# A change to a kernel

A Trainium2 kernel in Tile. Each change is traced through the code before it is run; then its result is given, and at the end why.

## The inputs

From the reference program:

~~~python
D_MODEL = 1024
BATCH = 1
SEQ = 512
DEPTH = 1
RMS_EPS = 1e-6
NEG_INF = -1e30
S5_WIDTH = D_MODEL // 2
S5_GROUP = 16
S5_GROUPS = S5_WIDTH // S5_GROUP
S5_STATE = 64
N_Q_HEADS = 16
N_KV_HEADS = 4
HEAD_DIM = 64
Q_PER_KV = N_Q_HEADS // N_KV_HEADS
WINDOW = 128
ATTN_BLOCK = 128
N_BUCKETS = 32
MAX_DISTANCE = 128
PEER_HEADS = 8
PEER_KEY_DIM = 128
N_SUB_KEYS = 128
N_EXPERTS = N_SUB_KEYS * N_SUB_KEYS
PEER_TOPK = 16
PEER_TOKEN_BLOCK = 128
Q_WIDTH = N_Q_HEADS * HEAD_DIM
KV_WIDTH = N_KV_HEADS * HEAD_DIM
GATE_WIDTH = 2 * D_MODEL
IN_WIDTH = S5_WIDTH + Q_WIDTH + 2 * KV_WIDTH + GATE_WIDTH
DEPTH_2 = 2
A_HEADS = 4
A_QK_DIM = 64
A_V_DIM = 2 * A_QK_DIM
B_Q_HEADS = 8
B_KV_HEADS = 2
B_HEAD_DIM = 64
BAND_BLOCK = 128
C_HEADS = 4
C_Q_RANK = 384
C_KV_RANK = 256
C_NOPE_DIM = 128
C_ROPE_DIM = 64
C_V_DIM = 128
ROPE_THETA = 10000.0
Q_BLOCK = 128
MIX_WIDTH = 512
N_BRANCH = 3
D_FF = 2816
EPS = 1e-6
NEG_INF_2 = -1e30
A_QK_COLS = A_HEADS * 2 * A_QK_DIM
def setup_inputs(seed=0):
    out = dict(first_inputs(seed))
    for name, value in second_inputs(seed + 1).items():
        if name != "x":
            out[name + "_2"] = value
    return out
def setup_inputs(seed=0):
    import zlib
    import numpy as np
    out = dict(_drawn_inputs(seed))
    spreads = {}
    factors = {'ln1_g': 7.16,
     'b_gate': 8.0,
     's5_lambda_re': 8.0,
     's5_log_step': 2.674,
     's5_b_re': 3.605,
     's5_b_im': 3.636,
     's5_c_re': 3.603,
     's5_c_im': 3.57,
     'q_norm_g': 8.0,
     'k_norm_g': 8.0,
     'rel_bias_table': 5.329,
     'attn_sinks': 8.0,
     'ln2_g': 8.0,
     'peer_w_query': 2.982,
     'peer_sub_keys': 2.987,
     'peer_u': 3.305,
     'peer_v': 2.954,
     'b_gate_2': 8.0,
     'b_sinks_2': 25.291,
     'c_q_norm_2': 8.0,
     'c_kv_norm_2': 8.0,
     'a_subln_2': 4.993,
     'ffn2_norm_2': 4.389}
    for name, (base, spread) in spreads.items():
        noise = np.random.default_rng([zlib.crc32(name.encode()), seed]).standard_normal(out[name].shape)
        drawn = base * np.exp(spread * noise) if base else spread * noise
        out[name] = __import__('jax').numpy.asarray(drawn.astype(out[name].dtype))
    for name, factor in factors.items():
        out[name] = (out[name] * factor).astype(out[name].dtype)
    return out
~~~

## The kernel

This version passes the check below. Parts that the changes do not touch are left out, as marked.

~~~python
# ... lines 1 to 5 stand in the diff
from concourse import mybir
from concourse.masks import make_identity
F32 = mybir.dt.float32
F32R = mybir.dt.float32r
U32 = mybir.dt.uint32
AF = mybir.ActivationFunctionType
ALU = mybir.AluOpType
AX = mybir.AxisListType
PSUM = bass.MemoryType.PSUM
DRAM = bass.MemoryType.DRAM
P = 128
D = 1024
S = 512
ND = D // P
NT = S // P
EPS = 1e-6
FT = 22
NEG = -1e30
MAGIC = 12582912.0
def bc(ap, shape):
    return ap.to_broadcast(shape)
class Mat:
    def __init__(self, k, ap, on_pool=None, pool=None, bufs=None):
        if isinstance(on_pool, int):
# ... lines 30 to 53 stand in the diff
    WH = 2
    def __init__(self, ctx, tc, A, cols):
        self.ctx, self.tc, self.nc, self.A = ctx, tc, tc.nc, A
        self.n = 0
        nc = self.nc
        self.const = ctx.enter_context(tc.tile_pool(name="const", bufs=1, reuse_waits="tile"))
        self.stream = ctx.enter_context(tc.tile_pool(name="stream", bufs=2))
        self.ps = ctx.enter_context(tc.tile_pool(name="ps", bufs=2, space=PSUM))
        self.xT = self.const.tile([P, ND, S], F32, name="xT")
        self.ident = self.const.tile([P, P], F32, name="ident")
        make_identity(nc, self.ident)
        self.ones = self.const.tile([P, P], F32, name="ones")
# ... lines 66 to 75 left out
    def col(self, name, i=0, n=1):
        o = self.off[name] + i
        return self.colt[:, o:o + n]
    def bank(self, tag, bufs):
        return self.ps.tile([P, S], F32, tag=tag, bufs=bufs, name=f"{tag}{self.uid()}")
# ... lines 81 to 84 left out
    def tr(self):
        return self.bank("tr", 2)
    def pv(self):
        return self.bank("pv", 1)
    def t(self, pool, shape, tag, bufs=None, dt=F32):
        return pool.tile(shape, dt, tag=tag, bufs=bufs, name=f"{tag}_{self.uid()}")
# ... lines 91 to 93 left out
        nc.vector.tensor_tensor(lo, src, hi.bitcast(F32), op=ALU.subtract)
    def split_g(self, hi, lo, src, g):
        nc = self.nc
        nc.scalar.activation(hi, src, AF.Copy, scale=g)
        nc.vector.scalar_tensor_tensor(lo, src, g, hi.bitcast(F32), op0=ALU.mult, op1=ALU.subtract)
    def proj(self, w, u0, xs, ps=None, first=True, last=True):
        nc = self.nc
        if ps is None:
            ps = self.mm()
        n = len(xs)
        for k, (xh, xl) in enumerate(xs):
            wh, wl = w.unit(u0 + k)
            nc.tensor.matmul(ps, wh, xh, start=(first and k == 0), stop=False)
            nc.tensor.matmul(ps, wh, xl, start=False, stop=False)
            nc.tensor.matmul(ps, wl, xh, start=False, stop=(last and k == n - 1))
        return ps
    def rstd(self, pool, ss, n, dim, tag, bufs=2):
        nc = self.nc
        v = self.t(pool, [P, n], tag + "v", 2)
        nc.vector.tensor_scalar(v, ss, 1.0 / dim, EPS, op0=ALU.mult, op1=ALU.add)
        r = self.t(pool, [P, n], tag, bufs)
        nc.gpsimd.tensor_tensor(r, v, bc(self.mhalf, [P, n]), op=ALU.pow)
        return r
    def col_to_row(self, rcol, dst=None):
        nc = self.nc
        ps = self.tr()
        for tt in range(NT):
            nc.tensor.transpose(ps[:, tt * P:(tt + 1) * P], bc(rcol[:, tt:tt + 1], [P, P]), self.ident)
# ... lines 122 to 153 stand in the diff
        for tt in range(NT):
            nc.tensor.transpose(ps[:, tt * P:(tt + 1) * P], src[:, tt * P:(tt + 1) * P], self.ident)
        v = self.t(pool, [P, NT, P], tag, bufs)
        nc.scalar.copy(v, ps.rearrange("p (a b) -> p a b", a=NT))
        return v
    def stack_q(self, pool, src, g=None, tag="qs", bufs=4):
        nc = self.nc
        out = []
        for b in range(2):
            a, o = slice(64 * b, 64 * b + 64), slice(64 - 64 * b, 128 - 64 * b)
            q = self.t(pool, [P, S], tag, bufs, F32R)
            if g is None:
                nc.scalar.copy(q[a], src[a])
                nc.vector.tensor_tensor(q[o], src[a], q[a].bitcast(F32), op=ALU.subtract)
            else:
                nc.scalar.activation(q[a], src[a], AF.Copy, scale=g[a])
                nc.vector.scalar_tensor_tensor(q[o], src[a], g[a], q[a].bitcast(F32), op0=ALU.mult,
                                               op1=ALU.subtract)
            out.append(q)
        return out
    def stack_k1(self, pool, src, b, tag="ks", bufs=4):
# ... lines 175 to 179 left out
        nc.scalar.copy(kh[a], src[a])
        nc.scalar.copy(kh[o], src[a])
# ... lines 182 to 192 stand in the diff
                pa = self.proj(w13, 16 * f, xs)
                a = self.t(pool, [P, S], "a", 2)
                nc.vector.tensor_tensor(a, pa, rbc, op=ALU.mult)
                nc.scalar.activation(a, a, AF.Silu)
                pg = self.proj(w13, 16 * f + 8, xs)
                g = self.t(pool, [P, S], "g", 2)
                nc.vector.tensor_tensor(g, pg, rbc, op=ALU.mult)
# ... lines 200 to 208 stand in the diff
        T = self.t(pool, [P, S], tag, bufs)
        nc.vector.tensor_tensor(T, pz, rbc, op=ALU.mult)
        nc.scalar.activation(T, T, AF.Tanh, bias=bcol, scale=0.5)
        return T
    def half_cols(self, pool, name, n):
# ... lines 214 to 230 stand in the diff
        self.dist = pool.tile([P, W], F32, name="dist")
        nc.gpsimd.iota(self.dist, pattern=[[1, W]], base=-384, channel_multiplier=-1,
# ... lines 233 to 241 stand in the diff
        self.nc.vector.tensor_tensor_reduce(out=e, in0=ps, in1=bias, scale=1.0, scalar=-3.0e38, op0=ALU.add,
                                            op1=ALU.max, accum_out=m)
    def transpose_rows(self, p, nb, pt, c0):
        nc = self.nc
        ps = self.tr()
# ... lines 247 to 249 left out
    def pv_mm(self, ps, v, kbs, pt, cols=slice(0, P)):
        nc = self.nc
# ... lines 252 to 258 stand in the diff
            for d in range(ND):
# ... lines 260 to 289 stand in the diff
        for i in range(2):
            nc.vector.tensor_tensor(pr[:64, i:i + 1], self.col(f"a_lambda_{l}", 2 * i)[:64],
                                    self.col(f"a_lambda_{l}", 2 * i + 1)[:64], op=ALU.mult)
        pl = self.tr()
        nc.tensor.matmul(pl[:, :2], self.ones[:64], pr[:64], start=True, stop=True)
# ... lines 295 to 301 left out
        nc.vector.tensor_tensor(nlam, ee[:, 1:2], ee[:, 0:1], op=ALU.subtract)
# ... lines 303 to 308 stand in the diff
            nc.scalar.mul(bias, self.dist, -8.0 * slope)
            q = self.stack_q(pool, proj_in(3 * h))
            kf = proj_in(3 * h + 1)
            k = [self.stack_k1(pool, kf, b) for b in range(2)]
            v = self.to_tokens(pool, proj_in(3 * h + 2), "vt", 2)
            po = self.pv()
            for qp in range(2):
                pt = self.t(pool, [P, NT, 2 * P], "pt", 2)
                for qi in range(2):
# ... lines 318 to 321 left out
                    for i in range(2):
# ... lines 323 to 328 left out
                        es.append(e)
# ... lines 330 to 334 left out
                    nc.vector.tensor_tensor(c[:, 1:2], c[:, 1:2], nlam, op=ALU.mult)
# ... lines 336 to 341 stand in the diff
            ss = self.sumsq(pool, [o], "e", 6)
            r = self.rstd(pool, ss, NT, P, "ro")
# ... lines 344 to 359 stand in the diff
            hs = slice(2 * hp, 2 * hp + 2)
            for n in range(NT):
                lo, hi = max(n - 1, 0), min(n + 1, NT - 1)
                nb = hi - lo + 1
                K = nb * P
                d0 = (lo - n + 1) * P
                pt = self.t(pool, [P, NT, 2 * P], "pt", 2)
# ... lines 367 to 370 left out
                for j in range(2):
# ... lines 372 to 377 left out
                    es.append(e)
# ... lines 379 to 385 left out
                nc.vector.reciprocal(c, c)
# ... lines 387 to 398 stand in the diff
        def latent(m0, n, gname, tag):
            hi = self.t(pool, [P, n, S], tag + "h", 1, F32R)
            lo = self.t(pool, [P, n, S], tag + "l", 1, F32R)
            fs = []
            for i in range(n):
                f = proj_in(m0 + i)
                self.split_g(hi[:, i], lo[:, i], f, self.col(gname, i))
                fs.append(f)
            r = self.rstd(pool, self.sumsq(pool, fs, "e", 6), NT, n * P, "r" + tag)
            rb = self.t(pool, [P, S], "rb" + tag, 1)
            self.col_to_row(r, rb)
            return [(hi[:, i], lo[:, i]) for i in range(n)], rb
        cq, rq = latent(18, 3, f"c_q_norm_{l}", "cq")
        ckv, rkv = latent(21, 2, f"c_kv_norm_{l}", "ckv")
        ps = self.proj(w_in, 8 * 23, xs)
        csk = self.t(pool, [P, S], "csr", 1)
        nc.vector.tensor_tensor(csk, self.cs, rbc, op=ALU.mult)
# ... lines 416 to 423 left out
        def part(w, u, xx, r):
            ps = self.proj(w, u, xx)
            f = self.t(pool, [P, S], "tf", 3)
            nc.vector.tensor_tensor(f, ps, r, op=ALU.mult)
            return f
        def two(f, tag):
            a = self.t(pool, [P, S], tag, 4, F32R)
# ... lines 431 to 436 stand in the diff
            kn = two(part(w_ukv, 4 * h, ckv, rkv), "ks")
            v = self.to_tokens(pool, part(w_ukv, 4 * h + 2, ckv, rkv), "vt", 2)
            po = self.pv()
            for q2 in range(2):
                pt = self.t(pool, [P, NT, 2 * P], "pt", 2)
                for qi in range(2):
# ... lines 443 to 446 left out
                    for i, (a, b) in enumerate(pairs):
# ... lines 448 to 451 left out
                    nc.vector.tensor_reduce(m, ps, axis=AX.X, op=ALU.max)
                    nc.vector.tensor_scalar(m, m, -scale, None, op0=ALU.mult)
                    nc.scalar.activation(e, ps, AF.Exp, bias=m, scale=scale, accum_out=c)
# ... lines 455 to 471 stand in the diff
    def s5_params(self, pool):
        nc = self.nc
        N = 16
        def small(tag, n=N):
            return self.t(pool, [P, n], tag, 1)
        tt = nc.vector.tensor_tensor
        two = small("two")
        nc.vector.memset(two, 2.0)
        lr, li, ls = self.col("s5_lambda_re", 0, N), self.col("s5_lambda_im", 0, N), self.col("s5_log_step", 0, N)
        L = math.log2(math.e)
        Lh = math.floor(L * 2048) / 2048
        xh = self.t(pool, [P, N], "lsh", 1, F32R)
        xl = self.t(pool, [P, N], "lsl", 1, F32R)
        self.split(xh, xl, ls)
        y1, y2, p1, step = small("y1"), small("y2"), small("p1"), small("step")
        nc.vector.tensor_scalar(y1, xh.bitcast(F32), Lh, None, op0=ALU.mult)
        nc.vector.tensor_scalar(y2, xh.bitcast(F32), L - Lh, None, op0=ALU.mult)
        nc.vector.scalar_tensor_tensor(y2, xl.bitcast(F32), L, y2, op0=ALU.mult, op1=ALU.add)
        nc.gpsimd.tensor_tensor(p1, two, y1, op=ALU.pow)
        nc.gpsimd.tensor_tensor(step, two, y2, op=ALU.pow)
        tt(step, step, p1, op=ALU.mult)
        mag = small("mag")
        tt(mag, lr, step, op=ALU.mult)
# ... lines 495 to 497 left out
        tt(phi, li, step, op=ALU.mult)
# ... lines 499 to 514 left out
        tt(cn, cn, cn, op=ALU.mult)
# ... lines 516 to 521 left out
        tt(den, lr, lr, op=ALU.mult)
        tt(u, li, li, op=ALU.mult)
        tt(den, den, u, op=ALU.add)
        nc.vector.reciprocal(den, den)
        cr, ci = small("cr"), small("ci")
        tt(u, ar, lr, op=ALU.mult)
        tt(v, ai, li, op=ALU.mult)
        tt(cr, u, v, op=ALU.add)
        tt(u, ai, lr, op=ALU.mult)
        tt(v, ar, li, op=ALU.mult)
        tt(ci, u, v, op=ALU.subtract)
        tt(cr, cr, den, op=ALU.mult)
        tt(ci, ci, den, op=ALU.mult)
        br = self.t(pool, [P, N, 16], "s5br", 1)
# ... lines 536 to 542 left out
        tt(bbr, br, crb, op=ALU.mult)
        tt(tmp, bi, cib, op=ALU.mult)
        tt(bbr, bbr, tmp, op=ALU.subtract)
        tt(bbi, bi, crb, op=ALU.mult)
        tt(tmp, br, cib, op=ALU.mult)
        tt(bbi, bbi, tmp, op=ALU.add)
# ... lines 549 to 559 left out
    def s5_quarter(self, pool, a, par, u, y):
        nc = self.nc
        mag, sn, cn, src, ex = par
        tt = nc.vector.tensor_tensor
# ... lines 564 to 577 left out
        co = self.t(pool, [P, 4, S], "cos", 1)
        si = self.t(pool, [P, 4, S], "sin", 1)
# ... lines 580 to 604 left out
        py = self.pv()
        for q in range(4):
            C, Z = co[:, q], si[:, q]
# ... lines 608 to 622 left out
            hr, hi, t3, t4 = (self.t(pool, [P, S], n, 2) for n in ("hr", "hi", "t1", "t2"))
# ... lines 624 to 635 left out
    def bias_scratch(self, pool, dpool):
        nc = self.nc
        tab = self.t(pool, [32, 16], "rtab", 1)
        oh = self.t(pool, [32, P], "roh", 1)
        nc.sync.dma_start(tab, self.A["rel_bias_table"])
        nc.sync.dma_start(oh, self.A["t5_onehot"])
        ps = self.tr()
# ... lines 643 to 651 left out
    def first(self):
        tc, nc, A = self.tc, self.nc, self.A
        with tc.tile_pool(name="b1", bufs=1, reuse_waits="tile") as pool, tc.tile_pool(name="b1d", bufs=1, space=DRAM) as dpool:
            w_in = Mat(self, A["w_in"], 2)
            T1 = self.xT
            T2 = self.t(pool, [P, ND, S], "T2", 1)
            qr = self.t(pool, [P, ND, S], "qr", 1)
# ... lines 659 to 669 stand in the diff
                for i in range(4):
                    lin(i, u[:, i])
                par = self.s5_params(pa)
# ... lines 673 to 679 left out
                def gates(n):
                    nonlocal m
                    for _ in range(n):
# ... lines 683 to 688 left out
                        else:
                            i = m - 16
                            T = (T1 if i < 8 else T2)[:, i % 8]
                            nc.vector.tensor_tensor(T, self.proj(w_in, 8 * m, xs), rbc, op=ALU.mult)
                            nc.scalar.activation(T, T, AF.Tanh, bias=hb[:, i:i + 1], scale=0.5)
                        m += 1
                        if 4 < m <= 12 and m % 2 == 0:
                            rq.append(self.head_ss(pool, [qr[:, m - 6], qr[:, m - 5]], "rq", 4))
                        if m == 14:
                            rk.append(self.head_ss(pool, [kr[:, 0], kr[:, 1]], "rk", 1))
                for a in range(4):
                    self.s5_quarter(pa, a, par, u[:, a], u[:, a])
                    gates(7)
            mix = T1
            with tc.tile_pool(name="b1b", bufs=1, reuse_waits="tile") as pb:
# ... lines 704 to 715 stand in the diff
        ys = [(yh[:, i], yl[:, i]) for i in range(4)]
        for i in range(4):
            pb = self.proj(w, 8 * i, ys)
            b = self.t(pool, [P, S], "gb", 2)
            nc.scalar.activation(b, pb, AF.Tanh, scale=0.5)
            pa = self.proj(w, 8 * i + 4, ys)
            nc.vector.scalar_tensor_tensor(b, b, 1.0, pa, op0=ALU.add, op1=ALU.mult)
# ... lines 723 to 725 left out
        for m in range(ND):
            ps = self.proj(wb, 4 * m, gs)
            nc.vector.scalar_tensor_tensor(mix[:, m], mix[:, m], 1.0, ps, op0=ALU.add, op1=ALU.mult)
    def head_ss(self, pool, tiles, tag, bufs):
        nc = self.nc
        n = len(tiles)
# ... lines 732 to 738 stand in the diff
                                 start=True, stop=True)
        r = self.rstd(pool, ps[:, :NT * 2 * n], NT * 2 * n, 64, tag, bufs)
        return r.rearrange("p (t h) -> p t h", t=NT)
    def attention1(self, pool, qr, kr, vr, rep, rq, rk):
        tc, nc, A = self.tc, self.nc, self.A
        gq = self.t(pool, [P, 1], "gq", 1)
        nc.vector.tensor_scalar(gq, self.col("q_norm_g"), 0.125, None, op0=ALU.mult)
        nsink = self.t(pool, [P, 16], "nsink", 1)
        nc.vector.tensor_scalar(nsink, self.col("attn_sinks", 0, 16), -1.0, None, op0=ALU.mult)
# ... lines 748 to 759 left out
        for kh in range(4):
# ... lines 761 to 768 left out
            for n in range(NT):
# ... lines 770 to 772 left out
                W = nb * P
# ... lines 774 to 803 left out
                for b in range(nb):
                    pt = self.tr()
# ... lines 806 to 809 left out
                    pts.append(ph)
                po = self.pv()
                for b in range(nb):
                    nc.tensor.matmul(po[:64], V[kh // 2][:, k0 // P + b, c], pts[b], start=(b == 0), stop=(b == nb - 1))
                v = po[:64].rearrange("p (i b q) -> p i b q", i=2, b=2)
                for b in range(2):
# ... lines 816 to 823 stand in the diff
        wb = Mat(self, self.A["w_attn_branch"], 2)
        for m in range(ND):
            ps = self.proj(wb, 8 * m, asp)
            nc.vector.scalar_tensor_tensor(T2[:, m], T2[:, m], 1.0, ps, op0=ALU.add, op1=ALU.mult)
            nc.gpsimd.tensor_tensor(mix[:, m], mix[:, m], T2[:, m], op=ALU.add)
    def peer(self):
        tc, nc, A = self.tc, self.nc, self.A
        NE, E0, EARLY, C = 128, 36, 96, 64
        with tc.tile_pool(name="ped", bufs=1, space=DRAM) as dpool, tc.tile_pool(name="peu", bufs=1, reuse_waits="tile") as pool:
            G = dpool.tile([S // C, P, NE, C], F32, name="gates")
# ... lines 834 to 840 stand in the diff
                while done < min(n, EARLY):
                    h = self.t(pool, [P, S], "He", 3)
                    nc.scalar.copy(h, self.proj(wu, 8 * done, xs))
                    nc.sync.dma_start(H[done], h)
                    done += 1
            with tc.tile_pool(name="pet", bufs=1, reuse_waits="tile") as pt:
                ids = self.route(pt, Mat(self, A["peer_w_query"]), xs, rbc, lambda f: early(int(E0 * f)))
                with tc.tile_pool(name="gb", bufs=1, reuse_waits="tile") as pg:
                    for c in range(S // C):
# ... lines 850 to 856 stand in the diff
                            g = self.t(pv, [P, S // C, 4, C], "G", 2)
                            nc.sync.dma_start(g, G.rearrange("c p j t -> p c j t")[:, :, j:j + 4])
                        h = self.t(pv, [P, S], "H", 8)
                        if j < EARLY:
                            nc.sync.dma_start(h, H[j])
                            nc.vector.tensor_tensor(h, h, rbc, op=ALU.mult)
                        else:
                            nc.vector.tensor_tensor(h, self.proj(wu, 8 * j, xs), rbc, op=ALU.mult)
# ... lines 865 to 867 left out
                        wh = self.t(pv, [P, S], "Wh", 11, F32R)
# ... lines 869 to 877 stand in the diff
        NH, KK = 8, 16
# ... lines 879 to 887 left out
        with tc.tile_pool(name="rt", bufs=1, reuse_waits="tile") as pk:
# ... lines 889 to 915 left out
    def topk(self, pool, q, sk, iota, tt, i1T, i2T, gT):
        nc = self.nc
        tt_ = nc.vector.tensor_tensor
        NH, KK = 8, 16
        s = self.t(pool, [P, 2 * NH, P], "ts", 2)
        for hp in range(NH // 2):
# ... lines 922 to 952 left out
        N = NH * KK
# ... lines 954 to 970 left out
        for i, p in enumerate((p1, p2)):
            oh = self.t(pool, [P, N, KK], "sel", 1)
# ... lines 973 to 983 left out
        nc.vector.tensor_reduce(sm, g, axis=AX.X, op=ALU.add)
        nc.vector.reciprocal(sm, sm)
        tt_(g, g, bc(sm.unsqueeze(2), [P, NH, KK]), op=ALU.mult)
        ps = self.tr()
        for i, x in enumerate((res[0], res[1], g.rearrange("p a b -> p (a b)"))):
            nc.tensor.transpose(ps[:, i * P:(i + 1) * P], x, self.ident)
        for i, dst in enumerate((i1T, i2T, gT)):
# ... lines 991 to 1001 stand in the diff
    dist = np.arange(P)
    large = 16 + (np.log(np.maximum(dist, 1) / 16.0) / math.log(8.0) * 16).astype(np.int64)
    b = np.where(dist < 16, dist, np.minimum(large, 31))
    oh = (np.arange(32)[:, None] == b[None, :]).astype(np.float32)
    return _c(oh[:, ::-1])
def _rope():
# ... lines 1008 to 1010 left out
    c, s = np.cos(ang).T, np.sin(ang).T
    return _c(np.concatenate([c, c, -s, s], 0).astype(np.float32))
# ... lines 1013 to 1027 left out
def _uq_cols():
    cols = []
    for h in range(4):
        pe = 192 * h + 128 + np.arange(64)
        cols += [192 * h + np.arange(128), pe, np.roll(pe, 32)]
    return np.concatenate(cols)
def prepare(i):
    i = {k: np.asarray(v) for k, v in i.items()}
    A, cols, off = {}, [], {}
# ... lines 1037 to 1053 left out
        A[n] = _c(i[n][0].reshape(16, P, 16).transpose(1, 0, 2))
    for n in ("s5_c_re", "s5_c_im"):
        A[n] = _c(i[n][0].transpose(0, 2, 1).reshape(16, P, 16).transpose(1, 0, 2))
# ... lines 1057 to 1059 left out
        A[n] = _blocks(i[n][0])
# ... lines 1061 to 1067 left out
    for l in range(2):
        for w in ("ffn1", "ffn2"):
            addc(f"{w}_norm_{l}", _col(i[f"{w}_norm_2"][l]))
            A[f"{w}_w13_{l}"] = _blocks(i[f"{w}_w13_2"][l][:, inter])
            A[f"{w}_w2_{l}"] = _blocks(i[f"{w}_w2_2"][l])
        addc(f"mix_norm_{l}", _col(i["mix_norm_2"][l]))
        addc(f"b_gate_{l}", _col(i["b_gate_2"][l]))
        al = i["a_lambda_2"][l].T
        addc(f"a_lambda_{l}", np.concatenate([al, al], 0))
        addc(f"a_subln_{l}", _col(i["a_subln_2"][l]))
        addc(f"b_sinks_{l}", np.tile(i["b_sinks_2"][l][None], (P, 1)))
        addc(f"c_q_norm_{l}", _col(i["c_q_norm_2"][l]))
# ... lines 1080 to 1087 stand in the diff
    return A, off
def build(tc, A, off):
    with ExitStack() as ctx:
        k = Kern(ctx, tc, A, off)
        k.first()
        k.peer()
# ... lines 1094 to 1102 stand in the diff
    from concourse.bass_utils import run_bass_kernel_spmd
    arrays, off = prepare(inputs)
    nc = bacc.Bacc("TRN2", target_bir_lowering=False, num_devices=1)
    A = {n: nc.dram_tensor(n, a.shape, mybir.dt.from_np(a.dtype), kind="ExternalInput").ap() for n, a in arrays.items()}
    A["outT"] = nc.dram_tensor("outT", (ND, P, S), F32, kind="ExternalOutput").ap()
# ... lines 1108 to 1110 left out
    out = np.asarray(r.results[0]["outT"]).reshape(D, S)
    return _c(out.T)[None]
~~~

## The check

Each version is built for the chip and then run in the instruction-level simulator with its race detector on. The run must end, and the outputs must be finite and agree with the reference within bounds. A version can fail by a data race, a semaphore race, a deadlock, NaN or inf, wrong values, a read of memory that it has not written, or a refusal by the build. The simulator fills memory that was never written with NaN and refuses most reads of bytes that still belong to an earlier tile. Tile gives a tile its slot at its first write; tiles of one tag take their slots in the order in which the code first writes them, while other ready work may be reordered; a deadlock over slots is found when the kernel is built. The race detector takes semaphore waits and drains, with what follows from them, as order. Queue order serves between TensorE's matmuls and transposes, except in the row-tile case below; on another engine it does not order a compute instruction's write after an earlier compute instruction's read, whatever the distance. It also counts as data races, when nothing orders them, two engines on one PSUM bank and 32-partition quadrant, reads included; two matmuls from different row tiles of one tiling mode into one bank and quadrant; and two Pool instructions in which different Q7 cores both read or both write the same 16 partitions, the cores being counted from each operand's start partition. A wait on an engine's compute instruction covers its earlier compute instructions. Most reads of SBUF or PSUM bytes last written under another tensor's name are refused, padding included.

## Change 1, to the kernel above

~~~diff
--- before.py
+++ after.py
@@ -1,5 +1,5 @@
 import math
-from contextlib import ExitStack
+from contextlib import ExitStack, suppress
 import numpy as np
 import concourse.bass as bass
 import concourse.tile as tile
@@ -30,24 +30,26 @@
             n = on_pool
             on_pool = lambda c: c % n != 0
         self.k, self.ap, self.cur, self.on_pool = k, ap, {}, on_pool or (lambda c: False)
+        self.per = ap.shape[2] // P
         self.pool, (self.wr, self.wh) = pool or k.stream, bufs or (k.WR, k.WH)
     def unit(self, u):
-        c = u // 8
+        c = u // self.per
         if c not in self.cur:
             k, nc = self.k, self.k.nc
             if len(self.cur) > 1:
                 self.cur.pop(min(self.cur))
             n = k.uid()
-            raw = self.pool.tile([P, 1024], F32, tag="wr", bufs=self.wr, name=f"wr{n}")
+            w = self.per * P
+            raw = self.pool.tile([P, 1024], F32, tag="wr", bufs=self.wr, name=f"wr{n}")[:, :w]
             nc.sync.dma_start(raw, self.ap[c])
-            hi = self.pool.tile([P, 1024], F32R, tag="wh", bufs=self.wh, name=f"wh{n}")
+            hi = self.pool.tile([P, 1024], F32R, tag="wh", bufs=self.wh, name=f"wh{n}")[:, :w]
             nc.scalar.copy(hi, raw)
-            lo = self.pool.tile([P, 1024], F32R, tag="wl", bufs=self.wh, name=f"wl{n}")
+            lo = self.pool.tile([P, 1024], F32R, tag="wl", bufs=self.wh, name=f"wl{n}")[:, :w]
             eng = nc.gpsimd if self.on_pool(c) else nc.vector
             eng.tensor_tensor(lo, raw, hi.bitcast(F32), op=ALU.subtract)
             self.cur[c] = (hi, lo)
         hi, lo = self.cur[c]
-        j = u % 8
+        j = u % self.per
         return hi[:, j * P:(j + 1) * P], lo[:, j * P:(j + 1) * P]
 class Kern:
     WR = 3
@@ -122,32 +124,46 @@
         if dst is not None:
             nc.scalar.copy(dst, ps)
         return ps
-    def sumsq(self, pool, xs, tag, bufs=2, into=None):
-        nc = self.nc
-        n = len(xs)
+    def sum_rows(self, ps, q):
+        for tt in range(NT):
+            self.nc.tensor.matmul(ps[:, tt:tt + 1], q[:, tt * P:(tt + 1) * P], self.ones[:, 0:1], start=True, stop=True)
+    def sumsq(self, pool, xs, tag, bufs=2):
+        nc = self.nc
         ps = self.tr()
-        v = ps[:, :NT * n].rearrange("p (t k) -> p t k", t=NT)
-        for k, x in enumerate(xs):
-            q = into[k] if into else self.t(pool, [P, S], tag, bufs)
+        acc = None
+        for x in xs:
+            q = self.t(pool, [P, S], tag, bufs)
             nc.scalar.activation(q, x, AF.Square)
-            for tt in range(NT):
-                nc.tensor.matmul(v[:, tt, k:k + 1], q[:, tt * P:(tt + 1) * P], self.ones[:, 0:1],
-                                 start=True, stop=True)
-        if n == 1:
-            return ps[:, :NT]
-        r = self.t(pool, [P, NT], "ssq", 2)
-        nc.vector.tensor_reduce(r, v, axis=AX.X, op=ALU.add)
-        return r
-    def norm(self, pool, gname, tag="sq", bufs=2, into=None):
-        xh = self.t(pool, [P, ND, S], "xh", 1, F32R)
-        xl = self.t(pool, [P, ND, S], "xl", 1, F32R)
-        for d in range(ND):
-            self.split_g(xh[:, d], xl[:, d], self.xT[:, d], self.col(gname, d))
-        ss = self.sumsq(pool, [self.xT[:, d] for d in range(ND)], tag, bufs, into)
-        r = self.rstd(pool, ss, NT, D, "rn")
-        rbc = self.t(pool, [P, S], "rbc", 1)
+            if acc is not None:
+                nc.vector.tensor_tensor(q, q, acc, op=ALU.add)
+            acc = q
+        self.sum_rows(ps, acc)
+        return ps[:, :NT]
+    def xparts(self):
+        return [self.t(self.const, [P, ND, S], n, 1, F32R) for n in ("xh", "xl")]
+    def norm_start(self, gname):
+        self.ng = gname
+        self.acc = self.t(self.const, [P, S], "rbc", 1)
+        if gname != "final_norm":
+            self.xh, self.xl = self.xparts()
+    def norm_tile(self, d):
+        nc = self.nc
+        x = self.xT[:, d]
+        if self.ng != "final_norm":
+            self.split_g(self.xh[:, d], self.xl[:, d], x, self.col(self.ng, d))
+        if d == 0:
+            nc.scalar.activation(self.acc, x, AF.Square)
+        else:
+            q = self.t(self.const, [P, S], "sq", 2)
+            nc.scalar.activation(q, x, AF.Square)
+            nc.vector.tensor_tensor(self.acc, self.acc, q, op=ALU.add)
+    def norm_end(self):
+        ss = self.tr()
+        self.sum_rows(ss, self.acc)
+        r = self.rstd(self.const, ss[:, :NT], NT, D, "rn")
+        rbc = self.t(self.const, [P, S], "rbc", 1)
         self.col_to_row(r, rbc)
-        return [(xh[:, d], xl[:, d]) for d in range(ND)], rbc
+        return [(self.xh[:, d], self.xl[:, d]) for d in range(ND)], rbc
     def to_tokens(self, pool, src, tag, bufs):
         nc = self.nc
         ps = self.tr()
@@ -182,11 +198,10 @@
         nc.vector.tensor_tensor(kl[a], src[a], kh[a].bitcast(F32), op=ALU.subtract)
         nc.vector.tensor_tensor(kl[o], src[a], kh[a].bitcast(F32), op=ALU.subtract)
         return kh, kl
-    def swiglu(self, l, w):
+    def swiglu(self, l, w, xs, rbc, after):
         tc, nc, A = self.tc, self.nc, self.A
         w13, w2 = Mat(self, A[f"{w}_w13_{l}"]), Mat(self, A[f"{w}_w2_{l}"])
         with tc.tile_pool(name=f"ffn{l}{w}", bufs=1, reuse_waits="tile") as pool:
-            xs, rbc = self.norm(pool, f"{w}_norm_{l}")
             hh = self.t(pool, [P, FT, S], "hh", 1, F32R)
             hl = self.t(pool, [P, FT, S], "hl", 1, F32R)
             for f in range(FT):
@@ -200,9 +215,11 @@
                 nc.vector.tensor_tensor(g, a, g, op=ALU.mult)
                 self.split(hh[:, f], hl[:, f], g)
             hs = [(hh[:, f], hl[:, f]) for f in range(FT)]
+            self.norm_start(after)
             for d in range(ND):
                 po = self.proj(w2, FT * d, hs)
                 nc.vector.scalar_tensor_tensor(self.xT[:, d], po, 0.5, self.xT[:, d], op0=ALU.mult, op1=ALU.add)
+                self.norm_tile(d)
     def gate(self, w, m, xs, rbc, bcol, pool, tag, bufs):
         nc = self.nc
         pz = self.proj(w, 8 * m, xs)
@@ -214,17 +231,18 @@
         h = self.t(pool, [P, n], "hb" + name, 1)
         self.nc.vector.tensor_scalar(h, self.col(name, 0, n), 0.5, None, op0=ALU.mult)
         return h
-    def out_proj(self, pool, w, mix, xd):
-        nc = self.nc
-        mh = self.t(pool, [P, ND, S], "xh", 1, F32R)
-        ml = self.t(pool, [P, ND, S], "xl", 1, F32R)
+    def out_proj(self, pool, w, mix, xd, after):
+        nc = self.nc
+        mh, ml = (self.t(pool, [P, ND, S], n, 1, F32R) for n in ("yh", "yl"))
         for d in range(ND):
             self.split(mh[:, d], ml[:, d], mix[:, d])
             nc.sync.dma_start(self.xT[:, d], xd[d])
         ms = [(mh[:, d], ml[:, d]) for d in range(ND)]
+        self.norm_start(after)
         for d in range(ND):
             po = self.proj(w, 8 * d, ms)
             nc.vector.scalar_tensor_tensor(self.xT[:, d], po, 0.5, self.xT[:, d], op0=ALU.mult, op1=ALU.add)
+            self.norm_tile(d)
     def consts2(self, pool):
         nc = self.nc
         W = 896
@@ -233,9 +251,9 @@
                        allow_small_or_imprecise_dtypes=True)
         nc.scalar.activation(self.dist, self.dist, AF.Abs)
         self.distb = pool.tile([P, 384], F32, name="distb")
-        far = pool.tile([P, 384], F32, name="far")
-        nc.vector.tensor_scalar(far, self.dist[:, 256:640], 128.5, 1e30, op0=ALU.is_gt, op1=ALU.mult)
-        nc.vector.tensor_tensor(self.distb, self.dist[:, 256:640], far, op=ALU.add)
+        near = self.dist[:, 256:640]
+        nc.vector.tensor_scalar(self.distb, near, 128.5, 1e30, op0=ALU.is_gt, op1=ALU.mult)
+        nc.vector.tensor_tensor(self.distb, self.distb, near, op=ALU.add)
         self.cs = pool.tile([P, S], F32, name="cs")
         nc.sync.dma_start(self.cs, self.A["cs"])
     def biased(self, e, ps, bias, m):
@@ -252,7 +270,7 @@
         n = len(kbs)
         for i, kb in enumerate(kbs):
             nc.tensor.matmul(ps, v[:, kb, cols], pt[:, i], start=(i == 0), stop=(i == n - 1))
-    def mixer2(self, l):
+    def mixer2(self, l, xs, rbc):
         tc, nc, A = self.tc, self.nc, self.A
         with tc.tile_pool(name=f"mix{l}", bufs=1, reuse_waits="tile") as pool, tc.tile_pool(name=f"mixd{l}", bufs=1, space=DRAM) as dpool:
             xd = dpool.tile([ND, P, S], F32, name=f"xd{l}")
@@ -260,30 +278,41 @@
                 nc.sync.dma_start(xd[d], self.xT[:, d])
             w_in, w_gate = Mat(self, A[f"w_in_{l}"], 3), Mat(self, A[f"w_gate_{l}"], 3)
             w_br, w_out = Mat(self, A[f"w_branch_{l}"], 2), Mat(self, A[f"w_out_{l}"])
-            xs, rbc = self.norm(pool, f"mix_norm_{l}", "e", 6)
             mix = self.xT
             hb = self.half_cols(pool, f"b_gate_{l}", 24)
-            def proj_in(m):
-                ps = self.proj(w_in, 8 * m, xs)
-                t = self.t(pool, [P, S], "tf", 3)
-                nc.vector.tensor_tensor(t, ps, rbc, op=ALU.mult)
-                return t
-            for br, f in enumerate((self.branch_a, self.branch_b, self.branch_c)):
-                oh = self.t(pool, [P, 4, S], "oh", 1, F32R)
-                ol = self.t(pool, [P, 4, S], "ol", 1, F32R)
-                f(l, pool, proj_in, w_in, xs, rbc, oh, ol)
-                osp = [(oh[:, j], ol[:, j]) for j in range(4)]
-                T = [self.gate(w_gate, 8 * br + m, xs, rbc, hb[:, 8 * br + m:8 * br + m + 1], pool, "T", 8)
-                     for m in range(ND)]
-                for m in range(ND):
-                    pp = self.proj(w_br, 32 * br + 4 * m, osp)
-                    if br == 0:
-                        nc.vector.scalar_tensor_tensor(mix[:, m], T[m], 1.0, pp, op0=ALU.add, op1=ALU.mult)
-                    else:
-                        nc.vector.scalar_tensor_tensor(T[m], T[m], 1.0, pp, op0=ALU.add, op1=ALU.mult)
-                        nc.gpsimd.tensor_tensor(mix[:, m], mix[:, m], T[m], op=ALU.add)
-            self.out_proj(pool, w_out, mix, xd)
-    def branch_a(self, l, pool, proj_in, w_in, xs, rbc, oh, ol):
+            with tc.tile_pool(name=f"att{l}", bufs=1, reuse_waits="tile") as pa:
+                def proj_in(m):
+                    ps = self.proj(w_in, 8 * m, xs)
+                    t = self.t(pa, [P, S], "tf", 3)
+                    nc.vector.tensor_tensor(t, ps, rbc, op=ALU.mult)
+                    return t
+                steps = [f(l, pa, proj_in, w_in, xs, rbc) for f in (self.branch_a, self.branch_b, self.branch_c)]
+                next(steps[0])
+                for br in range(3):
+                    oh = self.t(pool, [P, 4, S], "oh", 1, F32R)
+                    ol = self.t(pool, [P, 4, S], "ol", 1, F32R)
+                    T = []
+                    def fill():
+                        n = 8 * br + len(T)
+                        if len(T) < ND:
+                            T.append(self.gate(w_gate, n, xs, rbc, hb[:, n:n + 1], pool, "T", 8))
+                    with suppress(StopIteration):
+                        steps[br].send((oh, ol, fill))
+                    while len(T) < ND:
+                        fill()
+                    if br < 2:
+                        next(steps[br + 1])
+                    osp = [(oh[:, j], ol[:, j]) for j in range(4)]
+                    for m in range(ND):
+                        pp = self.proj(w_br, 32 * br + 4 * m, osp)
+                        if br == 0:
+                            nc.vector.scalar_tensor_tensor(mix[:, m], T[m], 1.0, pp, op0=ALU.add, op1=ALU.mult)
+                        else:
+                            nc.vector.scalar_tensor_tensor(T[m], T[m], 1.0, pp, op0=ALU.add, op1=ALU.mult)
+                            nc.gpsimd.tensor_tensor(mix[:, m], mix[:, m], T[m], op=ALU.add)
+            with tc.tile_pool(name=f"mixo{l}", bufs=1, reuse_waits="tile") as po:
+                self.out_proj(po, w_out, mix, xd, f"ffn2_norm_{l}")
+    def branch_a(self, l, pool, proj_in, w_in, xs, rbc):
         nc = self.nc
         lam_init = 0.8 - 0.6 * math.exp(-0.3 * l)
         pr = self.t(pool, [P, 2], "lp", 1)
@@ -303,6 +332,7 @@
         nc.vector.tensor_scalar(nlam, nlam, -lam_init, None, op0=ALU.add)
         gs = self.t(pool, [P, 1], "gs", 1)
         nc.vector.tensor_scalar(gs, self.col(f"a_subln_{l}"), 1.0 - lam_init, None, op0=ALU.mult)
+        oh, ol, fill = yield
         for h in range(4):
             slope = 2.0 ** (-8.0 * (h + 1) / 4)
             bias = self.t(pool, [P, 896], "bias", 2)
@@ -336,6 +366,7 @@
                     nc.scalar.activation(es[1], es[1], AF.Copy, scale=c[:, 1:2])
                     nc.vector.scalar_tensor_tensor(es[0], es[0], c[:, 0:1], es[1], op0=ALU.mult, op1=ALU.add)
                     self.transpose_rows(es[0], NT, pt, qi * P)
+                fill()
                 self.pv_mm(po[:, 256 * qp:256 * qp + 256], v, range(NT), pt)
             o = self.t(pool, [P, S], "tf", 3)
             nc.scalar.copy(o, po)
@@ -344,16 +375,18 @@
             pr2 = self.col_to_row(r)
             nc.vector.scalar_tensor_tensor(o, o, gs, pr2, op0=ALU.mult, op1=ALU.mult)
             self.split(oh[:, h], ol[:, h], o)
-    def branch_b(self, l, pool, proj_in, w_in, xs, rbc, oh, ol):
+    def branch_b(self, l, pool, proj_in, w_in, xs, rbc):
         nc = self.nc
         kf = proj_in(12)
         k = [self.stack_k1(pool, kf, b) for b in range(2)]
         v = self.to_tokens(pool, proj_in(13), "vt", 2)
         nsink = self.t(pool, [P, 8], "nsink", 1)
         nc.vector.tensor_scalar(nsink, self.col(f"b_sinks_{l}", 0, 8), -1.0, None, op0=ALU.mult)
+        nextq = self.stack_q(pool, proj_in(14))
+        oh, ol, fill = yield
         for hp in range(4):
             kh = hp // 2
-            q = self.stack_q(pool, proj_in(14 + hp))
+            q = nextq
             bias = self.t(pool, [P, 2, 384], "bias", 2)
             for j in range(2):
                 nc.scalar.mul(bias[:, j], self.distb, -8.0 * 2.0 ** (-8.0 * (2 * hp + j + 1) / 8))
@@ -387,12 +420,16 @@
                 for j in range(2):
                     nc.vector.tensor_scalar(es[j][:, :K], es[j][:, :K], c[:, j:j + 1], None, op0=ALU.mult)
                     self.transpose_rows(es[j], nb, pt, j * P)
+                if n % 2:
+                    fill()
+                if n == 1 and hp < 3:
+                    nextq = self.stack_q(pool, proj_in(15 + hp))
                 po = self.pv()
                 self.pv_mm(po[:64, :256], v, range(lo, hi + 1), pt, slice(64 * kh, 64 * kh + 64))
                 for j in range(2):
                     d = slice(64 * j, 64 * j + 64), hp, slice(n * P, (n + 1) * P)
                     self.split(oh[d], ol[d], po[:64, j * P:(j + 1) * P])
-    def branch_c(self, l, pool, proj_in, w_in, xs, rbc, oh, ol):
+    def branch_c(self, l, pool, proj_in, w_in, xs, rbc):
         nc, A = self.nc, self.A
         w_uq, w_ukv = Mat(self, A[f"c_w_uq_{l}"], 3), Mat(self, A[f"c_w_ukv_{l}"], 3)
         scale = 192.0 ** -0.5
@@ -431,6 +468,7 @@
             b = self.t(pool, [P, S], tag, 4, F32R)
             self.split(a, b, f)
             return a, b
+        oh, ol, fill = yield
         for h in range(4):
             qn = two(part(w_uq, 6 * h, cq, rq), "qs")
             qp = two(part(w_uq, 6 * h + 3, cq, csq), "qs")
@@ -455,17 +493,15 @@
                     nc.vector.reciprocal(c, c)
                     nc.vector.tensor_scalar(e, e, c, None, op0=ALU.mult)
                     self.transpose_rows(e, NT, pt, qi * P)
+                fill()
                 self.pv_mm(po[:, 256 * q2:256 * q2 + 256], v, range(NT), pt)
             self.split(oh[:, h], ol[:, h], po)
     def finish(self):
         tc, nc = self.tc, self.nc
         with tc.tile_pool(name="fin", bufs=1, reuse_waits="tile") as pool:
-            ss = self.sumsq(pool, [self.xT[:, d] for d in range(ND)], "sq")
-            r = self.rstd(pool, ss, NT, D, "rn")
-            rbc = self.t(pool, [P, S], "rbc", 1)
-            self.col_to_row(r, rbc)
+            rbc = self.norm_end()[1]
             for d in range(ND):
-                o = self.t(pool, [P, S], "fo", 4)
+                o = self.t(pool, [P, S], "fo", 8)
                 nc.vector.scalar_tensor_tensor(o, self.xT[:, d], self.col("final_norm", d), rbc,
                                                op0=ALU.mult, op1=ALU.mult)
                 nc.sync.dma_start(self.A["outT"][d], o)
@@ -659,11 +695,12 @@
             kr = self.t(pool, [P, 2, S], "kr", 1)
             vr = self.t(pool, [P, 2, S], "vr", 1)
             u = self.t(pool, [P, 4, S], "u", 1)
+            self.norm_start("ln1_g")
             for d in range(ND):
                 nc.sync.dma_start(self.xT[:, d], A["xT"][d])
+                self.norm_tile(d)
             with tc.tile_pool(name="b1a", bufs=1, reuse_waits="tile") as pa:
-                co, si = (self.t(pa, [P, 4, S], n, 1) for n in ("cos", "sin"))
-                xs, rbc = self.norm(pa, "ln1_g", into=[co[:, i] for i in range(4)] + [si[:, i] for i in range(4)])
+                xs, rbc = self.norm_end()
                 hb = self.half_cols(pa, "b_gate", 16)
                 def lin(m, dst):
                     nc.vector.tensor_tensor(dst, self.proj(w_in, 8 * m, xs), rbc, op=ALU.mult)
@@ -704,12 +741,12 @@
                 self.attention1(pb, qr, kr, vr, rep, rq, rk[0])
                 self.glu(pb, u, mix)
                 self.attn_branch(pb, qr, T2, mix)
-                self.out_proj(pb, Mat(self, A["w_out"], 2), mix, A["xT"])
+            with tc.tile_pool(name="b1o", bufs=1, reuse_waits="tile") as po:
+                self.out_proj(po, Mat(self, A["w_out"], 2), mix, A["xT"], "ln2_g")
     def glu(self, pool, y, mix):
         nc, A = self.nc, self.A
         w, wb = Mat(self, A["s5_w_glu"], 3), Mat(self, A["w_s5_branch"], 3)
-        bh = self.t(pool, [P, ND, S], "xh", 1, F32R)
-        bl = self.t(pool, [P, ND, S], "xl", 1, F32R)
+        bh, bl = self.xparts()
         yh, yl, gh, gl = bh[:, :4], bl[:, :4], bh[:, 4:], bl[:, 4:]
         for i in range(4):
             self.split(yh[:, i], yl[:, i], y[:, i])
@@ -732,7 +769,7 @@
         ps = self.tr()
         v = ps[:, :NT * 2 * n].rearrange("p (t h) -> p t h", t=NT)
         for i, x in enumerate(tiles):
-            q = self.t(pool, [P, S], "hsq", 2)
+            q = self.t(self.const, [P, S], "sq", 2)
             nc.scalar.activation(q, x, AF.Square)
             for tt in range(NT):
                 nc.tensor.matmul(v[:, tt, 2 * i:2 * i + 2], q[:, tt * P:(tt + 1) * P], self.blk2,
@@ -816,8 +853,7 @@
                     nc.vector.tensor_copy(qr[64 * b:64 * b + 64, 2 * kh:2 * kh + 2, n * P:(n + 1) * P], v[:, :, b, :])
     def attn_branch(self, pool, ao, T2, mix):
         nc = self.nc
-        ah = self.t(pool, [P, ND, S], "xh", 1, F32R)
-        al = self.t(pool, [P, ND, S], "xl", 1, F32R)
+        ah, al = self.xparts()
         for i in range(ND):
             self.split(ah[:, i], al[:, i], ao[:, i])
         asp = [(ah[:, i], al[:, i]) for i in range(ND)]
@@ -834,7 +870,7 @@
             H = [dpool.tile([P, S], F32, name=f"acts{j}") for j in range(EARLY)]
             wu = Mat(self, A["peer_u"], lambda c: c < E0 + 4 or c % 2 == 0, pool, (4, 2))
             wv = Mat(self, A["peer_v"], 2, pool, (4, 2))
-            xs, rbc = self.norm(pool, "ln2_g")
+            xs, rbc = self.norm_end()
             done = 0
             def early(n):
                 nonlocal done
@@ -850,7 +886,8 @@
                         self.spread(pg, c, C, ids, G[c], lambda f: early(E0 + int((EARLY - E0 - 10) * (c + f) * C / S)))
             early(EARLY)
             with tc.tile_pool(name="pev", bufs=1, reuse_waits="tile") as pv:
-                for b in [*range(EARLY // 8, NE // 8), *range(EARLY // 8)]:
+                blocks = [*range(EARLY // 8, NE // 8), *range(EARLY // 8)]
+                for b in blocks:
                     ws = []
                     for j in range(8 * b, 8 * b + 8):
                         if j % 4 == 0:
@@ -869,9 +906,13 @@
                         wl = self.t(pv, [P, S], "Wl", 11, F32R)
                         self.split(wh, wl, h)
                         ws.append((wh, wl))
+                    if b == blocks[-1]:
+                        self.norm_start("ffn1_norm_0")
                     for d in range(ND):
                         ps = self.proj(wv, 64 * b + 8 * d, ws)
                         nc.vector.tensor_tensor(self.xT[:, d], self.xT[:, d], ps, op=ALU.add)
+                        if b == blocks[-1]:
+                            self.norm_tile(d)
     def route(self, pool, wq, xs, rbc, between):
         tc, nc, A = self.tc, self.nc, self.A
         tt_ = nc.vector.tensor_tensor
@@ -991,11 +1032,11 @@
             nc.scalar.copy(dst[:, tt * P:(tt + 1) * P], ps[:, i * P:(i + 1) * P])
 def _c(a):
     return np.ascontiguousarray(a)
-def _blocks(w):
+def _blocks(w, per=8):
     w = np.asarray(w)
     kt, mt = w.shape[0] // P, w.shape[1] // P
-    b = w.reshape(kt, P, mt, P).transpose(2, 0, 1, 3).reshape(-1, 8, P, P)
-    return _c(b.transpose(0, 2, 1, 3).reshape(-1, P, 8 * P))
+    b = w.reshape(kt, P, mt, P).transpose(2, 0, 1, 3).reshape(-1, per, P, P)
+    return _c(b.transpose(0, 2, 1, 3).reshape(-1, P, per * P))
 def _col(v):
     return np.asarray(v).reshape(-1, P).T
 def _t5_onehot():
@@ -1080,8 +1121,8 @@
         addc(f"c_kv_norm_{l}", _col(i["c_kv_norm_2"][l]))
         A[f"w_in_{l}"] = _blocks(i["w_in_2"][l][:, _in_cols()])
         A[f"w_gate_{l}"] = _blocks(i["w_gate_2"][l])
-        A[f"c_w_uq_{l}"] = _blocks(i["c_w_uq_2"][l].reshape(384, 768)[:, _uq_cols()])
-        A[f"c_w_ukv_{l}"] = _blocks(i["c_w_ukv_2"][l].reshape(256, 1024))
+        A[f"c_w_uq_{l}"] = _blocks(i["c_w_uq_2"][l].reshape(384, 768)[:, _uq_cols()], 6)
+        A[f"c_w_ukv_{l}"] = _blocks(i["c_w_ukv_2"][l].reshape(256, 1024), 4)
         A[f"w_branch_{l}"] = np.concatenate([_blocks(i["w_branch_2"][l][n]) for n in range(3)], 0)
         A[f"w_out_{l}"] = _blocks(i["w_out_2"][l])
     A["cols"] = _c(np.concatenate(cols, 1))
@@ -1094,9 +1135,9 @@
         with tc.tile_pool(name="c2", bufs=1, reuse_waits="tile") as pool:
             k.consts2(pool)
             for l in range(2):
-                k.swiglu(l, "ffn1")
-                k.mixer2(l)
-                k.swiglu(l, "ffn2")
+                k.swiglu(l, "ffn1", *k.norm_end(), f"mix_norm_{l}")
+                k.mixer2(l, *k.norm_end())
+                k.swiglu(l, "ffn2", *k.norm_end(), "final_norm" if l else "ffn1_norm_1")
         k.finish()
 def kernel(**inputs):
     import concourse.bacc as bacc
~~~

### Trace

1. The diff in order.
 - `Mat`: `per` comes from `ap.shape[2]`. Tags `wr`, `wh` and `wl` keep [P,1024] slots, with views of `per*P` columns.
 - `sumsq`: running sum in SBUF, then four one-column matmuls into a `tr` bank.
 - `norm` is split into `norm_start`, `norm_tile` and `norm_end`, with const-pool tags `xh`, `xl`, `rbc`, `sq`.
 - `swiglu`, `out_proj` and the last `peer` block compute the next norm tile by tile.
 - `consts2`: `distb` is built in place.
 - `mixer2`: generators, `fill()`, and pools `att` and `mixo`.
 - `branch_b`: prefetched q.
 - `finish`: `norm_end`, and `fo` with 8 buffers.
 - `first`, `glu`, `attn_branch`, `head_ss`: buffers move to const; pool `b1o` is new.
 - `_blocks`: `per` is 6 for uq and 4 for ukv.

2. `Mat` views. For `c_w_uq`, 384 rows give kt=3 and 1024 chosen columns give mt=8. That is 24 blocks, reshaped to 4 chunks of 6, so the array is [4,128,768] and `per`=6. For `c_w_ukv`, 2*8=16 blocks give 4 chunks of 4, [4,128,512]. Head h reads uq units 6h..6h+5, which is chunk h, and ukv units 4h..4h+3, also chunk h. With j = u % per, head 3 reads uq unit 23: chunk 3, j=5, columns 640..767, all written by the DMA, the copy and the subtract. Nothing reads the unwritten tail of a slot.

3. Does interleaving strand a cached weight tile, with `WH`=2 shared between all Mats of `stream`? `fill()` reads `w_gate` units 8n..8n+7, one whole chunk. `proj_in` reads one whole `w_in` chunk. In `branch_c` the accesses are uq h, uq h, ukv h, ukv h, then `fill()`, so no chunk is needed on both sides of a fill. `w_br` shares a chunk between m and m+1, but `next(steps[br + 1])` comes before that loop and the loop uses no other Mat. `w2` spans chunks (22d), while `norm_tile` uses no weights. At most one chunk is carried forward, so two slots suffice.

4. `rbc` with one buffer. `norm_start` makes acc under tag `rbc`, first written by `nc.scalar.activation(self.acc, x, AF.Square)` at d=0. In `swiglu` every `tensor_tensor(..., rbc)` stands in the f loop before it. In `norm_end` the matmuls of `sum_rows` are acc's last readers, and the second `rbc` is first written by `col_to_row`, which depends on them through r. The new tile's write waits for reads that do not depend on it; no cycle forms.

5. `xh`/`xl` with one buffer, use by use.
 - `first`: the ln1 parts are last read in `gates`. `glu` takes new ones, then `attn_branch`, each first written after the former's projections. `out_proj` puts its operands in `yh`/`yl`, so `norm_tile` can fill `xh` while `ms` is still being read.
 - `peer`: block order is 12..15, 0..11. The last `proj(wu, ...)` using xs is at j=127 in block 15. In block 11, `h` times `rbc` comes before `norm_start`.
 - `mixer2`: the last gates end before `out_proj`.
 Every old tile has its last reader before the new one's first write.

6. Are values of xT final when `norm_tile(d)` reads them? In `swiglu` and `out_proj` it follows the write of slice d. In `peer` only the last block calls it, after its addition. In `first` it follows the DMA of slice d; `gates` later overwrites xT as T1, a write after read on one tile that Tile tracks. In `mixer2` the copies to `xd` are traced before `mix` is written.

7. Sums. For d=0 acc is the square; d=1..7 add `sq` slots alternately, each read once at once. `sum_rows` gives out[token] = sum over partitions of acc, column tt, with `start=True` on each single matmul. The Trainium skill's PSUM page says such a start clears bits, not data, so columns 0..2 survive the start for column 3. `rstd` divides by D=1024. `sumsq` for `latent` keeps q and acc in tag `e` with 6 buffers, and at most two are live.

8. Generators. `next(steps[0])` reaches the yield; `send` for br=0 runs to StopIteration, which is suppressed. Then `next(steps[1])` runs branch_b's head, and br=1 is sent. The same holds for steps[2] at the end of br=1, and `if br < 2` guards the last. `fill` reads the current `br` and `T`; n = 8*br + len(T) runs 0..7, 8..15, 16..23. Fill calls are 4*2 in a, 4*2 in b (n=1 and 3), 4*2 in c: eight each. `T` has 8 slots; br=1's first T write waits for br=0's mix step m=0, traced earlier.

9. Slots `qs` (4) in `branch_b`. The head writes q(14) in two slots. At hp=0, n=1 q(15) takes the other two, and q(14) is read until n=3. At hp=1, n=1 q(16) takes q(14)'s slots, whose readers all ended in hp=0. At hp=3 no prefetch is made, and `branch_c` follows. `tf` (3) is consumed at once by `stack_q`; `fill` uses `T`, not `tf`. k takes four `ks` slots, and branch_a's k tiles have had their last read.

10. PSUM with `pv` of one buffer: in a and c `po` is open during `fill()`, whose gate takes an `mm` bank, not `pv`. In b `fill` and `stack_q` come before `self.pv()`. The `mm` buffer count is left out, but no score bank has a reader after the fill.

11. `finish`: for `final_norm` no new parts are made, yet `norm_end` slices `self.xh`. That makes views of the ffn2_norm_1 tile in the still-open const pool, and index [1] discards them. No instruction reads them.

12. `distb`: `tensor_scalar` writes 0 or 1e30, then `near` is added from SBUF; both inputs start at partition 0. `head_ss` writes const `sq` before its matmuls. `cos`/`sin` are still allocated in `s5_quarter`; only the preallocation goes.

13. Space. xh+xl (32 KiB), rbc and sq move to const from phase pools that held them or their equal. `yh`/`yl` add 32 KiB only in `b1o`/`mixo`, after `b1b`/`att` close. In `swiglu`: xT 16, const norm 38, stream 28, hh/hl 88, a/g 8, c2 7: 185 KiB plus small constants, against about 208, with the same large items as before.

14. Forecast: no fault follows from the printed lines. The riskiest new access is the write of new `xh`/`rbc` tiles under single-slot tags while a projection loop runs; `yh`/`yl` in `out_proj`, and `norm_start` placed after the last use of xs and rbc, close it. Leftover doubt sits in the unseen `mm` count and lines of `branch_c`. The version should run and agree.

Verdict before the run: it passes the check (chance of passing: 87 in 100).

### Result

The version passed the check.

## Why change 1 passed

A near version deadlocked:

~~~text
DeadlockException: Deadlock detected!
Tile wh3882_23600 (needed by I-23601, InstTensorCopy from kernel.py::44) is waiting for a slot of tag 'wh' of pool 'stream' (bufs=2); all of that tag's slots are held by wh3852_23483, wh3861_23521.
Tile wr3928_23830 (needed by I-23831, InstDMACopy from kernel.py::42) is waiting for a slot of tag 'wr' of pool 'stream' (bufs=3); all of that tag's slots are held by wr3882_23598, wr3896_23679, wr3899_23725.
If the tiles on a line above must be live at the same time, raise bufs= for their tag or give some of them another tag.
  line 1135, in kernel: with tile.TileContext(nc, schedule_with_timeline_sim=True) as tc:
~~~

From that version to this one (the hunks that bear on the fault; 12 others are left out):

~~~diff
--- before.py
+++ after.py
@@ -31,7 +31,8 @@
             on_pool = lambda c: c % n != 0
         self.k, self.ap, self.cur, self.on_pool = k, ap, {}, on_pool or (lambda c: False)
+        self.per = ap.shape[2] // P
         self.pool, (self.wr, self.wh) = pool or k.stream, bufs or (k.WR, k.WH)
     def unit(self, u):
-        c = u // 8
+        c = u // self.per
         if c not in self.cur:
             k, nc = self.k, self.k.nc
@@ -39,14 +40,15 @@
                 self.cur.pop(min(self.cur))
             n = k.uid()
-            raw = self.pool.tile([P, 1024], F32, tag="wr", bufs=self.wr, name=f"wr{n}")
+            w = self.per * P
+            raw = self.pool.tile([P, 1024], F32, tag="wr", bufs=self.wr, name=f"wr{n}")[:, :w]
             nc.sync.dma_start(raw, self.ap[c])
-            hi = self.pool.tile([P, 1024], F32R, tag="wh", bufs=self.wh, name=f"wh{n}")
+            hi = self.pool.tile([P, 1024], F32R, tag="wh", bufs=self.wh, name=f"wh{n}")[:, :w]
             nc.scalar.copy(hi, raw)
-            lo = self.pool.tile([P, 1024], F32R, tag="wl", bufs=self.wh, name=f"wl{n}")
+            lo = self.pool.tile([P, 1024], F32R, tag="wl", bufs=self.wh, name=f"wl{n}")[:, :w]
             eng = nc.gpsimd if self.on_pool(c) else nc.vector
             eng.tensor_tensor(lo, raw, hi.bitcast(F32), op=ALU.subtract)
             self.cur[c] = (hi, lo)
         hi, lo = self.cur[c]
-        j = u % 8
+        j = u % self.per
         return hi[:, j * P:(j + 1) * P], lo[:, j * P:(j + 1) * P]
 class Kern:
@@ -1019,9 +1033,9 @@
 def _c(a):
     return np.ascontiguousarray(a)
-def _blocks(w):
+def _blocks(w, per=8):
     w = np.asarray(w)
     kt, mt = w.shape[0] // P, w.shape[1] // P
-    b = w.reshape(kt, P, mt, P).transpose(2, 0, 1, 3).reshape(-1, 8, P, P)
-    return _c(b.transpose(0, 2, 1, 3).reshape(-1, P, 8 * P))
+    b = w.reshape(kt, P, mt, P).transpose(2, 0, 1, 3).reshape(-1, per, P, P)
+    return _c(b.transpose(0, 2, 1, 3).reshape(-1, P, per * P))
 def _col(v):
     return np.asarray(v).reshape(-1, P).T
@@ -1108,6 +1122,6 @@
         A[f"w_in_{l}"] = _blocks(i["w_in_2"][l][:, _in_cols()])
         A[f"w_gate_{l}"] = _blocks(i["w_gate_2"][l])
-        A[f"c_w_uq_{l}"] = _blocks(i["c_w_uq_2"][l].reshape(384, 768)[:, _uq_cols()])
-        A[f"c_w_ukv_{l}"] = _blocks(i["c_w_ukv_2"][l].reshape(256, 1024))
+        A[f"c_w_uq_{l}"] = _blocks(i["c_w_uq_2"][l].reshape(384, 768)[:, _uq_cols()], 6)
+        A[f"c_w_ukv_{l}"] = _blocks(i["c_w_ukv_2"][l].reshape(256, 1024), 4)
         A[f"w_branch_{l}"] = np.concatenate([_blocks(i["w_branch_2"][l][n]) for n in range(3)], 0)
         A[f"w_out_{l}"] = _blocks(i["w_out_2"][l])
~~~

The riskiest place is the `fill()` in `branch_c`. It loads a `w_gate` chunk from `stream` while `c_w_uq` and `c_w_ukv` share the same two `wh` slots.

In the near version every chunk held eight units. Head 0 reads uq units 0..5 of chunk 0, and head 1 still needs units 6 and 7. It reads ukv units 0..3 of chunk 0, and head 1 needs units 4..7. At the first `fill()` both `wh` slots therefore held tiles with later readers, and the gate's weights needed a third. The gate stands earlier in the code than head 1's reads, and those reads write `mm` tiles that come behind the gate's in the order of that tag, so nothing could free a slot. The message shows this form: `wh3882_23600` waits while `wh3852_23483` and `wh3861_23521` hold the tag. The `wr` line is likely the queue behind it, since `wr3882_23598` is among its holders. That these are the gate, uq and ukv tiles of head 0 is likely; the message names no matrix.

This version passes `6` and `4` to `_blocks`, and `c = u // self.per` follows. Head h then reads exactly uq chunk h and ukv chunk h, all before its first `fill()`. No chunk is needed on both sides of a fill. The rule, that a slot frees only after its tile's last reader, rests on the message and the code. The build found the deadlock, so no program reached a chip.

The trace in hindsight. The forecast was right, and step 3 decided it: "no chunk is needed on both sides of a fill". Step 2 supplied the counts, 24/6 and 16/4, four chunks each, and they recount correctly.

Step 13 is false where it says the norm tiles come from "phase pools that held them or their equal". In `mixer2` the squares used tag `e` with 6 buffers, which `latent` still uses, so const `sq` adds 4 KiB there. In `b1b` no `rbc` was held, so 2 KiB is added. The `swiglu` total of 185 KiB recounts correctly, and the build found room.

Step 10 left the `mm` count open, and step 14 the unseen lines of `branch_c`; the pass settles both for this build. Step 14 ranked single-slot `rbc` and `xh` as riskiest, while the near run shows the weight slots were.

To carry over. When work that loads weights is inserted between other projections from a shared two-slot pool, list for every cached chunk whether it has a reader after the insertion point, counting chunks by their real unit size. Two such chunks plus the inserted load exceed two slots.
